# A change to a kernel

A Trainium2 kernel in raw Bass for eight cores. Each change is traced through the code before it is run; then its result is given, and at the end why.

## The reference

~~~python
import math
import jax, jax.numpy as jnp
from jax import lax
import numpy as np
D_MODEL = 1024
BATCH = 16
SEQ = 2048
DEPTH = 1
DEC_BATCH = 8
DEC_SEQ = 2048
PAST_LEN = 128
N_HEADS = 8
HEAD_DIM = 64
V_HEAD_DIM = 2 * HEAD_DIM
QK_WIDTH = 2 * N_HEADS * HEAD_DIM
V_WIDTH = N_HEADS * V_HEAD_DIM
N_FOURIER_GROUPS = 4
FOURIER_GROUP = 128
FOURIER_WIDTH = N_FOURIER_GROUPS * FOURIER_GROUP
IN_WIDTH = 2 * QK_WIDTH + V_WIDTH + FOURIER_WIDTH
N_BRANCHES = 2
D_FF = 4 * D_MODEL
ROPE_THETA = 10000.0
Q_BLOCK = 128
EPS = 1e-6
LAMBDA_STD = 0.1
kernel_name = "gated_diffattn_fnet_encoder"
def rmsnorm(x, g):
    xf = x.astype(jnp.float32)
    y = xf * lax.rsqrt(jnp.mean(xf * xf, axis=-1, keepdims=True) + EPS)
    return (y * g.astype(jnp.float32)).astype(x.dtype)
def rope(x):
    S, Dh = x.shape[2], x.shape[3]
    half = Dh // 2
    freqs = ROPE_THETA ** (-jnp.arange(half, dtype=jnp.float32) * 2.0 / Dh)
    ang = jnp.arange(S, dtype=jnp.float32)[:, None] * freqs[None, :]
    cos, sin = jnp.cos(ang), jnp.sin(ang)
    xf = x.astype(jnp.float32)
    x1, x2 = xf[..., :half], xf[..., half:]
    out = jnp.concatenate([x1 * cos - x2 * sin, x2 * cos + x1 * sin], axis=-1)
    return out.astype(x.dtype)
def diff_attention(q, k, v, lam):
    B, H2, S, Dh = q.shape
    nb = S // Q_BLOCK
    qb = q.reshape(B, H2, nb, Q_BLOCK, Dh).transpose(2, 0, 1, 3, 4)
    scale = Dh ** -0.5
    def block(qblk):
        s = jnp.einsum('bhqd,bhkd->bhqk', qblk, k, preferred_element_type=jnp.float32) * scale
        p = jax.nn.softmax(s, axis=-1).reshape(B, N_HEADS, 2, Q_BLOCK, S)
        a = p[:, :, 0] - lam * p[:, :, 1]
        return jnp.einsum('bhqk,bhkd->bhqd', a.astype(v.dtype), v)
    o = lax.map(block, qb)
    return o.transpose(1, 2, 0, 3, 4).reshape(B, N_HEADS, S, V_HEAD_DIM)
def encoder_layer(x, lambda_init, g_mix, w_in, g_q, g_k, lam_q1, lam_k1, lam_q2, lam_k2,
                  g_sub, w_attn_br, w_four_br, w_gate, b_gate, w_out, g_mlp, w_up, w_down):
    B, S, _ = x.shape
    h = rmsnorm(x, g_mix)
    proj = h @ w_in
    q, k, v, f = jnp.split(proj, [QK_WIDTH, 2 * QK_WIDTH, 2 * QK_WIDTH + V_WIDTH], axis=-1)
    q = rmsnorm(q.reshape(B, S, 2 * N_HEADS, HEAD_DIM), g_q).transpose(0, 2, 1, 3)
    k = rmsnorm(k.reshape(B, S, 2 * N_HEADS, HEAD_DIM), g_k).transpose(0, 2, 1, 3)
    q, k = rope(q), rope(k)
    v = v.reshape(B, S, N_HEADS, V_HEAD_DIM).transpose(0, 2, 1, 3)
    lam = (jnp.exp(jnp.sum(lam_q1.astype(jnp.float32) * lam_k1.astype(jnp.float32)))
           - jnp.exp(jnp.sum(lam_q2.astype(jnp.float32) * lam_k2.astype(jnp.float32)))
           + lambda_init)
    o = diff_attention(q, k, v, lam)
    o = rmsnorm(o, g_sub) * (1.0 - lambda_init)
    o = o.transpose(0, 2, 1, 3).reshape(B, S, V_WIDTH)
    attn_out = o @ w_attn_br
    fg = f.reshape(B, S, N_FOURIER_GROUPS, FOURIER_GROUP).astype(jnp.float32)
    fr = jnp.real(jnp.fft.fft2(fg, axes=(1, 3), norm='ortho')).astype(x.dtype)
    four_out = fr.reshape(B, S, FOURIER_WIDTH) @ w_four_br
    gates = jax.nn.sigmoid((h @ w_gate + b_gate).astype(jnp.float32)).astype(x.dtype)
    gates = gates.reshape(B, S, N_BRANCHES, D_MODEL)
    mixed = gates[:, :, 0] * attn_out + gates[:, :, 1] * four_out
    x = x + mixed @ w_out
    h2 = rmsnorm(x, g_mlp)
    u = jnp.square(jax.nn.relu(h2 @ w_up))
    return x + u @ w_down
def setup_inputs(seed: int = 0) -> dict:
    key = jax.random.key(seed)
    ks = jax.random.split(key, 20)
    f32 = jnp.float32
    def nrm(k, shape, scale):
        return jax.random.normal(k, shape, f32) * scale
    def gain(k, shape):
        return 1.0 + 0.02 * jax.random.normal(k, shape, f32)
    L = DEPTH
    return {
        "x_prompt": jax.random.normal(ks[0], (BATCH, SEQ, D_MODEL), f32),
        "x_sample": jax.random.normal(ks[1], (DEC_BATCH, DEC_SEQ, D_MODEL), f32),
        "g_mix": gain(ks[2], (L, D_MODEL)),
        "w_in": nrm(ks[3], (L, D_MODEL, IN_WIDTH), D_MODEL ** -0.5),
        "g_q": gain(ks[4], (L, HEAD_DIM)),
        "g_k": gain(ks[5], (L, HEAD_DIM)),
        "lam_q1": nrm(ks[6], (L, HEAD_DIM), LAMBDA_STD),
        "lam_k1": nrm(ks[7], (L, HEAD_DIM), LAMBDA_STD),
        "lam_q2": nrm(ks[8], (L, HEAD_DIM), LAMBDA_STD),
        "lam_k2": nrm(ks[9], (L, HEAD_DIM), LAMBDA_STD),
        "g_sub": gain(ks[10], (L, V_HEAD_DIM)),
        "w_attn_br": nrm(ks[11], (L, V_WIDTH, D_MODEL), V_WIDTH ** -0.5),
        "w_four_br": nrm(ks[12], (L, FOURIER_WIDTH, D_MODEL), FOURIER_WIDTH ** -0.5),
        "w_gate": nrm(ks[13], (L, D_MODEL, N_BRANCHES * D_MODEL), D_MODEL ** -0.5),
        "b_gate": nrm(ks[14], (L, N_BRANCHES * D_MODEL), 0.02),
        "w_out": nrm(ks[15], (L, D_MODEL, D_MODEL), D_MODEL ** -0.5),
        "g_mlp": gain(ks[16], (L, D_MODEL)),
        "w_up": nrm(ks[17], (L, D_MODEL, D_FF), D_MODEL ** -0.5),
        "w_down": nrm(ks[18], (L, D_FF, D_MODEL), D_FF ** -0.5),
    }
def reference(x_prompt, x_sample, g_mix, w_in, g_q, g_k, lam_q1, lam_k1, lam_q2, lam_k2,
              g_sub, w_attn_br, w_four_br, w_gate, b_gate, w_out, g_mlp, w_up, w_down):
    yp, ys = x_prompt, x_sample
    for l in range(DEPTH):
        lambda_init = 0.8 - 0.6 * math.exp(-0.3 * l)
        params = (g_mix[l], w_in[l], g_q[l], g_k[l], lam_q1[l], lam_k1[l], lam_q2[l], lam_k2[l],
                  g_sub[l], w_attn_br[l], w_four_br[l], w_gate[l], b_gate[l], w_out[l],
                  g_mlp[l], w_up[l], w_down[l])
        yp = encoder_layer(yp, lambda_init, *params)
        ys = encoder_layer(ys, lambda_init, *params)
    return (yp, ys)
~~~

## The kernel

This version passes the check below. Parts that the changes do not touch are left out, as marked.

~~~python
import math
from contextlib import ExitStack
import numpy as np
import ml_dtypes
import concourse.bass as bass
import concourse.mybir as mybir
from concourse.bass_utils import run_bass_kernel_spmd
F32 = mybir.dt.float32
BF16 = mybir.dt.bfloat16
AF = mybir.ActivationFunctionType
ALU = mybir.AluOpType
AX = mybir.AxisListType
N_CORES = 8
SEQ = 2048
# ... lines 15 to 17 left out
NTC = SEQ // 512
# ... lines 19 to 22 left out
class Instr:
    __slots__ = ("eng", "fn", "deps", "is_dma", "sem", "target", "signal")
    def __init__(self, eng, fn, is_dma=False):
        self.eng = eng
# ... lines 27 to 59 left out
    def op(self, eng, fn, reads=(), writes=()):
# ... lines 61 to 64 left out
    def dma(self, eng, fn, slot, reads=(), writes=()):
# ... lines 66 to 129 left out
NPAIR = 14
O_P = 0
# ... lines 132 to 137 left out
O_H2T = 45568
# ... lines 139 to 141 left out
O_UT = 58880
# ... lines 143 to 151 left out
P_QK = (43008, 45056)
P_T0, P_T1 = 43008, 50688
P_TB = 83456
P_COS, P_SIN = 54784, 75264
LAG = 2
GATE_AT = 150
NSLOT = 166
def ovc(lo, n):
    return [("ov", c) for c in range(lo // CELL, (lo + n + CELL - 1) // CELL)]
def build_program(nseq, debug=False):
# ... lines 162 to 178 left out
    dft_d = din("dft", [2, 128, 4096], BF16)
# ... lines 180 to 183 left out
    wb_g = dscr("wb_g", [4, 128, 4096], BF16)
# ... lines 185 to 192 left out
    h_d = dscr("h_s", [128, 16384], BF16)
    fr_d = dscr("fr_s", [2, 128, 4, SEQ], BF16)
    with ExitStack() as st:
# ... lines 196 to 200 left out
        vecs = sb("vecs", [128, 36], F32)
        lams = sb("lams", [128, 4, 64], F32)
        sm = sb("sm", [128, 32], F32)
        nyq = sb("nyq", [128, 16], BF16)
        ycn = sb("ycn", [128, 4], BF16)
        ov = sb("ov", [128, OVN], BF16)
        ident, blk, rotm, ones, onesm, ccm, nscm, sel1, sel2 = [cmat[:, i, :] for i in range(9)]
        gm, gmlp, bg = vecs[:, 0:8], vecs[:, 8:16], vecs[:, 16:32]
        gq, gk, gsub = vecs[:, 32:33], vecs[:, 33:34], vecs[:, 34:35]
        epsc = sm[:, 0:1]
# ... lines 211 to 216 stand in the diff
            return ov[:, lo:lo + n].bitcast(F32)
        def bank(i):
            return pall[:, i, :]
        def bres(i):
            return ("bank", i)
        def MM(out, lhsT, rhs, start, stop, reads, writes, tp=None):
            if tp is None:
                P.op("pe", lambda e: e.matmul(out, lhsT=lhsT, rhs=rhs, start=start, stop=stop), reads, writes)
            else:
                P.op("pe", lambda e: e.matmul(out, lhsT=lhsT, rhs=rhs, start=start, stop=stop, tile_position=tp), reads, writes)
        def TR(out, in_, reads, writes):
            P.op("pe", lambda e: e.transpose(out, in_, ident), reads + ["cmat"], writes)
        def ACT(out, in_, func, reads, writes, bias=None, scale=None, accum_out=None):
            kw = {}
            if bias is not None:
                kw["bias"] = bias
            if scale is not None:
                kw["scale"] = scale
            if accum_out is not None:
                kw["accum_out"] = accum_out
            P.op("act", lambda e: e.activation(out=out, in_=in_, func=func, **kw), reads, writes)
        def TT(out, in0, in1, op, reads, writes, eng="dve"):
            P.op(eng, lambda e: e.tensor_tensor(out=out, in0=in0, in1=in1, op=op), reads, writes)
        def STT(out, in0, scalar, in1, op0, op1, reads, writes, eng="dve"):
            P.op(eng, lambda e: e.scalar_tensor_tensor(out=out, in0=in0, scalar=scalar, in1=in1, op0=op0, op1=op1), reads, writes)
        def TS1(out, in0, scalar1, op0, reads, writes, eng="dve"):
            P.op(eng, lambda e: e.tensor_scalar(out=out, in0=in0, scalar1=scalar1, scalar2=None, op0=op0), reads, writes)
        def TS2(out, in0, scalar1, scalar2, op0, op1, reads, writes, eng="dve"):
            P.op(eng, lambda e: e.tensor_scalar(out=out, in0=in0, scalar1=scalar1, scalar2=scalar2, op0=op0, op1=op1), reads, writes)
        def CP(out, in_, reads, writes, eng="dve"):
# ... lines 247 to 252 left out
        def DMA(q, out, in_, slot, reads, writes):
            P.dma(q, lambda e: e.dma_start(out=out, in_=in_), slot, reads=reads, writes=writes)
# ... lines 255 to 266 left out
        def conv(dst, src, res, late=None):
            sl = ("cv", ncv[0])
            ncv[0] += 1
            fn = lambda: DMA("pool", dst, src, sl, [], [res])
            if late is None:
# ... lines 272 to 274 left out
        late_list = []
        def conv_qk(n, after):
            hp, w = n // 2, n % 2
            d = wb_qk[hp].rearrange("p (w k n) -> p w k n", w=2, k=8)
            DMA("pool", d[:, w], w_in_r[:, :, w * 1024 + hp * 256:w * 1024 + (hp + 1) * 256], ("cvq", n), after, [("wqk", hp, w)])
        for jp in range(4):
            d = wb_g[jp].rearrange("p (w k n) -> p w k n", w=2, k=8)
            for w in range(2):
                conv(d[:, w], w_gate_r[:, :, w * 1024 + jp * 256:w * 1024 + (jp + 1) * 256], ("wg", jp, w), late_list)
        for ch in range(2):
            conv(wb_at[ch].rearrange("p (k n) -> p k n", k=8), w_attn_r[:, :, ch * 512:(ch + 1) * 512], ("wat", ch), late_list)
        conv(wb_fo.rearrange("p (k n) -> p k n", k=4), w_four_r, ("wfo",), late_list)
        for ch in range(2):
            conv(wb_out[ch].rearrange("p (k n) -> p k n", k=8), w_out_r[:, :, ch * 512:(ch + 1) * 512], ("wout", ch), late_list)
        for fg in range(8):
            conv(wb_up[fg].rearrange("p (k n) -> p k n", k=8), w_up_r[:, :, fg * 512:(fg + 1) * 512], ("wup", fg), late_list)
        for ch in range(2):
            for o in range(4):
                conv(wb_down[ch * 4 + o].rearrange("p (f n) -> p f n", f=8), w_down_r[:, o * 8:(o + 1) * 8, ch * 512:(ch + 1) * 512],
                     ("wdown", ch * 4 + o), late_list)
        for c, c0 in ((0, 2048), (2, 3072), (1, 2560)):
            conv(wb_vf[c].rearrange("p (k n) -> p k n", k=8), w_in_r[:, :, c0:c0 + 512], ("wvf", c), late_list)
# ... lines 297 to 309 stand in the diff
        def rms_rstd(ss_col, rs_col, reads, tagw):
            ACT(sm[:, rs_col:rs_col + 1], sm[:, ss_col:ss_col + 1], AF.Ln, reads + ["sm_eps"], [tagw + "ln"], bias=epsc, scale=1.0 / DM)
            ACT(sm[:, rs_col:rs_col + 1], sm[:, rs_col:rs_col + 1], AF.Exp, [tagw + "ln"], [tagw], scale=-0.5)
        cur = [0]
        events = {}
        def at(slot, fn):
            assert slot >= cur[0], (slot, cur[0])
            events.setdefault(slot, []).append(fn)
# ... lines 318 to 321 left out
        def wadd(key, src, ncols, reads, q, view=None):
            windex[key] = len(wlist)
            wlist.append((src, ncols, reads, q, view))
        def wchunk_fill(s, qc):
            for ch in range(2):
                wadd((s, qc, "at", ch), wb_at[ch], 4096, [("wat", ch)], "sp")
            wadd((s, qc, "fo"), wb_fo, 4096, [("wfo",)], "sp")
            for ch in range(2):
                wadd((s, qc, "out", ch), wb_out[ch], 4096, [("wout", ch)], "sp")
            for fg in range(8):
# ... lines 332 to 350 stand in the diff
            if i < 3:
                return
            while any(r not in P.writer for r in reads):
                late_list.pop(0)()
            b = i % NRING
            lo = O_RING + b * 4096
            dst = ovb(lo, ncols)
            if view is not None:
                dst = dst.rearrange(view[0], **view[1])
            DMA(q, dst, src, ("ring", b, q), reads, [("ring", b)])
        def wpump():
            while wnext[0] < len(wlist):
                i = wnext[0]
                if i >= NRING and wrel.get(i - NRING, 1 << 30) > cur[0] - LAG:
# ... lines 365 to 369 left out
        def wuse(key):
            i = windex[key]
            while wnext[0] <= i:
                j = wnext[0]
                assert j < NRING or (j - NRING) in wrel, (key, j)
                wissue(j)
                wnext[0] += 1
            return O_RING + (i % NRING) * 4096, [("ring", i % NRING)]
        def wdone(key):
            wrel[windex[key]] = cur[0]
        fill = [None, 0.0]
        def run_fill(credit):
            while fill[0] is not None and credit > 0:
                try:
                    c = next(fill[0])
                except StopIteration:
                    fill[0] = None
                    fill[1] = 0.0
                    return 0.0
                credit -= c
                fill[1] -= c
            return credit
        bcnt = [0]
        def nb():
            b = bcnt[0] % 8
            bcnt[0] += 1
            return b
        fcnt = [0]
        def fb():
# ... lines 399 to 405 stand in the diff
            for j in range(8):
                if j % 4 == 0:
                    wlo, wr = wuse((s, qc, "at", j // 4))
                bA = fb()
                for hh in range(8):
                    MM(bank(bA), ovb(wlo + hh * 512 + (j % 4) * 128, 128), ovb(oto + hh * 512, 512), hh == 0, hh == 7,
                       ovc(oto + hh * 512, 512) + wr, [bres(bA)])
                    if hh == 3:
                        yield 4
                o_s0 = O_UT + j * 2048
                TT(ovf(o_s0, 1024), bank(bA), ovf(o_s0, 1024), ALU.mult, [bres(bA)] + ovc(o_s0, 1024), ovc(o_s0, 1024))
                if j % 4 == 3:
                    wdone((s, qc, "at", j // 4))
                yield 4
            DMA("pool", ovf(O_X1, 8192).rearrange("p (t d) -> p t d", t=4), x_d[r0:r0 + 512, :].rearrange("(t p) d -> p t d", p=128),
                "x1", [], ovc(O_X1, 8192))
            wlo, wr = wuse((s, qc, "fo"))
            for j in range(8):
                bB = fb()
                for g in range(4):
                    MM(bank(bB), ovb(wlo + g * 1024 + j * 128, 128), ovb(O_FRC + g * 512, 512), g == 0, g == 3,
                       ovc(O_FRC + g * 512, 512) + wr, [bres(bB)])
                o_s0, o_s1 = O_UT + j * 2048, O_UT + j * 2048 + 1024
                TT(ovf(o_s1, 1024), bank(bB), ovf(o_s1, 1024), ALU.mult, [bres(bB)] + ovc(o_s1, 1024), ovc(o_s1, 1024))
                TT(ovb(O_MIX + j * 512, 512), ovf(o_s0, 1024), ovf(o_s1, 1024), ALU.add, ovc(o_s0, 2048), ovc(O_MIX + j * 512, 512))
                yield 4
            wdone((s, qc, "fo"))
# ... lines 433 to 452 left out
            for tt in range(4):
                for ch in range(2):
                    wlo, wr = wo[ch]
# ... lines 456 to 462 left out
                    TT(ovf(xo, 1024), bank(b), ovf(xo, 1024), ALU.add, [bres(b)] + ovc(xo, 1024), ovc(xo, 1024))
                    if tt == 3:
                        wdone((s, qc, "out", ch))
                    yield 4
                d_norm(tt)
                if tt >= 1:
                    d_tr(tt - 1)
                    yield 2
            yield 16
            d_tr(3)
            yield 6
            for fg in range(8):
                wlo, wr = wuse((s, qc, "up", fg))
                for f4 in range(4):
                    f = fg * 4 + f4
                    b = fb()
                    for k in range(8):
                        MM(bank(b), ovb(wlo + k * 512 + f4 * 128, 128),
                           ovb(O_H2T, 4096).rearrange("p (t k c) -> p t k c", t=4, k=8)[:, :, k, :], k == 0, k == 7,
                           ovc(O_H2T, 4096) + wr, [bres(b)])
                        if k == 3:
                            yield 4
                    rl = O_RL + (f % 4) * 512
                    if f % 2 == 0:
                        ACT(ovb(rl, 512), bank(b), AF.Relu, [bres(b)], ovc(rl, 512))
                    else:
                        TS1(ovb(rl, 512), bank(b), 0.0, ALU.max, [bres(b)], ovc(rl, 512))
                    TT(ovb(O_UT + f * 512, 512), ovb(rl, 512), ovb(rl, 512), ALU.mult, ovc(rl, 512), ovc(O_UT + f * 512, 512))
# ... lines 491 to 496 stand in the diff
                    for o in range(4):
                        wlo, wr = wuse((s, qc, "down", ch * 4 + o))
                        for f8 in range(8):
                            f = o * 8 + f8
                            MM(bank(b), ovb(O_UT + f * 512 + tt * 128, 128), ovb(wlo + f8 * 512, 512), f == 0, f == 31,
                               ovc(O_UT + f * 512, 512) + wr, [bres(b)])
                            if f8 == 3:
                                yield 4
                        if tt == 3:
                            wdone((s, qc, "down", ch * 4 + o))
                        if o < 3:
                            yield 4
                    xo = O_X1 + tt * 2048 + ch * 1024
                    TT(ovf(xo, 1024), bank(b), ovf(xo, 1024), ALU.add, [bres(b)] + ovc(xo, 1024), ovc(xo, 1024))
                    yield 4
# ... lines 512 to 517 stand in the diff
            DMA("sp", ovb(O_KD[i], 2048), k_d[h], ("kd", i), [("ks", h)], ovc(O_KD[i], 2048))
        def load_v(h):
# ... lines 520 to 532 stand in the diff
            it = slot_item(i)
            if it is None:
                return
            kind, h, kt = it
            sl, bi = i % 2, h % 2
            if kind == "u":
                for m in range(2):
                    rows = slice(64 * m, 64 * m + 64)
                    MM(bank(2 * sl + m), ov[rows, O_KD[bi] + kt * 128:O_KD[bi] + (kt + 1) * 128], ov[rows, O_QD[bi]:O_QD[bi] + 512], True, True,
                       ovc(O_KD[bi] + kt * 128, 128) + ovc(O_QD[bi], 512), [bres(2 * sl + m)])
            elif kind == "c":
                for part in range(2):
                    for m, sel in ((0, sel1), (1, sel2)):
                        rows = slice(64 * m, 64 * m + 64)
                        MM(bank(2 * sl + m), sel[rows, :], ov[rows, O_LH + part * 512:O_LH + part * 512 + 512], part == 0, part == 1,
                           ovc(O_LH + part * 512, 512) + ["cmat"], [bres(2 * sl + m)])
            else:
                ms_mm(2 * sl)
        def ms_mm(b):
            MM(bank(b), onesm, ovb(O_SQ, 512), True, False, ovc(O_SQ, 512) + ["cmat"], [bres(b)])
            MM(bank(b), onesm, ovb(O_E, 512), False, True, ovc(O_E, 512) + ["cmat"], [bres(b)])
# ... lines 554 to 561 stand in the diff
                return
            kind, h, kt = it
            sl = i % 2
            if kind == "u":
                lo = plo(gp0 + 8 * h + kt // 2)
                u = kt % 2
                ACT(ovb(lo, 2048).rearrange("p (m u c) -> p m u c", m=2, u=2)[:, :, u, :], pall[:, 2 * sl:2 * sl + 2, :], AF.Exp,
                    [bres(2 * sl), bres(2 * sl + 1)], ovc(lo + u * 512, 512) + ovc(lo + 1024 + u * 512, 512), scale=0.125)
            elif kind == "c":
                ACT(ovf(O_L1, 2048).rearrange("p (m c) -> p m c", m=2), pall[:, 2 * sl:2 * sl + 2, :], AF.Ln,
                    [bres(2 * sl), bres(2 * sl + 1)], ovc(O_L1, 2048))
                TT(ovf(O_L2, 1024), ovf(O_L1, 1024), ovf(O_L2, 1024), ALU.subtract, ovc(O_L1, 2048), ovc(O_L2, 1024))
            else:
                ms_act(2 * sl)
        def sums(gp, j):
            lo = plo(gp)
            for g in range(4):
                MM(pall[32 * g:32 * g + 32, B_S, :], ones[:, 0:32], ovb(lo + g * 512, 512), j == 0, j == 7,
                   ovc(lo + g * 512, 512) + ["cmat"], [bres(B_S)], tp=(0, 32 * g))
        def cstep(step):
            if step == 0:
                CP(ovb(O_LH, 512), bank(B_S), [bres(B_S)], ovc(O_LH, 512))
                TT(ovb(O_LH + 512, 512), bank(B_S), ovb(O_LH, 512), ALU.subtract, [bres(B_S)] + ovc(O_LH, 512), ovc(O_LH + 512, 512))
            else:
                ACT(ovf(O_L2, 1024), ovf(O_L2, 1024), AF.Exp, ovc(O_L2, 1024), ovc(O_L2, 1024))
                TS1(ovb(O_C, 1024).rearrange("p (u c) -> p u c", u=2), ovf(O_L2, 1024).unsqueeze(1).to_broadcast([128, 2, 512]), neglam, ALU.mult,
                    ovc(O_L2, 1024) + ["neglam"], ovc(O_C, 1024))
                ACT(ovb(O_E, 512), ovf(O_L1, 1024), AF.Exp, ovc(O_L1, 1024) + ["sm_lneps"], ovc(O_E, 512), bias=lneps, scale=2.0)
        def comb(gp):
# ... lines 591 to 593 left out
        def pv(h, gp, j):
            lo = plo(gp)
            for u in range(2):
                kt = 2 * j + u
                MM(bank(B_O), ovb(O_V[h % 2] + kt * 128, 128), ovb(lo + u * 512, 512), kt == 0, kt == 15,
                   ovc(O_V[h % 2], 2048) + ovc(lo + u * 512, 512), [bres(B_O)])
        def fin(h, qc, step):
            if step == 0:
                CP(ovf(O_OB, 1024), bank(B_O), [bres(B_O)], ovc(O_OB, 1024))
            elif step == 1:
                TT(ovb(O_SQ, 512), ovf(O_OB, 1024), ovf(O_OB, 1024), ALU.mult, ovc(O_OB, 1024), ovc(O_SQ, 512), eng="pool")
            else:
                lo = O_OT[qc % 2] + h * 512
                STT(ovb(lo, 512), ovf(O_OB, 1024), gsub8, ovf(O_RS, 1024), ALU.mult, ALU.mult,
                    ovc(O_OB, 1024) + ovc(O_RS, 1024) + ["gsub8"], ovc(lo, 512))
        gbanks = (6, 7, 0, 1, 2, 3)
        def gate_tile(s, qc, g):
            j, gi = g // 2, g % 2
            wlo, wr = wuse((s, qc, "g", j // 2))
            b = gbanks[g % 6]
            for k in range(8):
                MM(bank(b), ovb(wlo + gi * 2048 + k * 256 + (j % 2) * 128, 128),
                   ovb(O_H2T, 4096).rearrange("p (t k c) -> p t k c", t=4, k=8)[:, :, k, :], k == 0, k == 7,
                   ovc(O_H2T, 4096) + wr, [bres(b)])
            lo = O_UT + g * 1024
            ACT(ovf(lo, 1024), bank(b), AF.Sigmoid, [bres(b), "vecs"], ovc(lo, 1024), bias=bg[:, 8 * gi + j:8 * gi + j + 1], scale=1.0)
            if g % 4 == 3:
                wdone((s, qc, "g", j // 2))
        def run_events():
# ... lines 623 to 676 stand in the diff
                    it = slot_item(i - 3) if i >= 3 else None
                    if it is not None and it[0] == "u":
                        sums(gp0 + 8 * it[1] + it[2] // 2, it[2] // 2)
                wpump()
                cur[0] += 1
        def x_at(s, t):
            return 49664 + t * 2048 if s > 0 and t < 2 else P_X[t % 3]
        def hb_at(s, t):
            return (53760, 43520)[t] if s > 0 and t < 2 else P_HB[t % 2]
        def x_load(s, t):
            lo = x_at(s, t)
            DMA("sp", ovf(lo, 2048), x_d[s * SEQ + t * 128:s * SEQ + (t + 1) * 128, :], ("xa", lo), [], ovc(lo, 2048))
        def a0_norm(s, t):
            i = t % 2
            lo, hl = x_at(s, t), hb_at(s, t)
            xa, c_xa = ovf(lo, 2048), ovc(lo, 2048)
            hb, c_hb = ovb(hl, 1024), ovc(hl, 1024)
            ACT(hb, xa, AF.Square, c_xa, c_hb + [("ssx", i)], accum_out=sm[:, 10 + i:11 + i])
            rms_rstd(10 + i, 12 + i, [("ssx", i)], "rsx%d" % i)
            TS1(hb, xa, sm[:, 12 + i:13 + i], ALU.mult, c_xa + ["rsx%d" % i], c_hb)
        def prep(s):
            def rope_load():
                DMA("sp", ovf(P_COS, 4096), rope_d[:, 0, :], "cos", [], ovc(P_COS, 4096))
                DMA("sp", ovf(P_SIN, 4096), rope_d[:, 1, :], "sin", [], ovc(P_SIN, 4096))
# ... lines 701 to 729 left out
            def proj(t, c):
                wlo, wr = wuse((s, "vf", c))
                if s == 0:
                    i = windex[(s, "vf", c)]
                    wr = wr + [("ringh", i, 0), ("ringh", i, 1)]
# ... lines 735 to 781 left out
            for t in range(NT):
                if t + 2 < NT:
                    a0_norm(s, t + 2)
                    if t + 5 < NT:
                        x_load(s, t + 5)
# ... lines 787 to 801 left out
                elif t < 12:
                    proj(t, 0)
                    proj(t, 2)
                    proj(t, 1)
                elif t == 15:
                    for c in (0, 2, 1):
                        for t4 in range(12, 16):
                            proj(t4, c)
                        wdone((s, "vf", c))
                        cur[0] += LAG
# ... lines 812 to 818 stand in the diff
                        conv_qk(n, ovc(P_HT + t * 1024, 1024))
                cur[0] += 1
            cur[0] += LAG
            wpump()
            O_YC, O_YS, O_WS = 47104, 47616, 48128
# ... lines 824 to 831 stand in the diff
                yield 1
                CP(ycn[:, :], pall[:, bn, 0:4], [bres(bn)], ["ycn"])
                yield 2
                for g in range(4):
                    MM(pall[:, bn2, g:g + 1], ccm, ycn[:, g:g + 1], True, True, ["ycn", "cmat"], [bres(bn2)])
                for g in range(4):
                    CP(frT[:, g, 1024:1025], pall[:, bn2, g:g + 1], [bres(bn2)], frc(g, 1024, 1))
                yield 1
                for rnd in (1, 0):
# ... lines 841 to 847 stand in the diff
                            if rnd == 1:
                                srcs = ((2, y), (4 if y == 0 else 3, 1 - y))
                                for i, (a, tab) in enumerate(srcs):
                                    for t in range(4):
                                        MM(bank(b), ovb(u_at(a, t) + g * 128, 128), ovb(wlo + tab * 2048 + t * 512, 512), i == 0 and t == 0, i == 1 and t == 3,
                                           ovc(u_at(a, t), 512) + wr, [bres(b)])
                                        if t % 2 == 1:
                                            yield 2
                            else:
                                for cl in range(2):
                                    for t in range(4):
                                        MM(pall[:, b, cl * 256:(cl + 1) * 256], ovb(u_at(cl, t) + g * 128, 128),
                                           ovb(wlo + cl * 2048 + y * 1024 + t * 256, 256), t == 0, t == 3, ovc(u_at(cl, t), 512) + wr, [bres(b)])
                                    yield 2
                            if y == 0:
                                CP(ovb(O_YC, 512), bank(b), [bres(b)], ovc(O_YC, 512), eng="act")
                            else:
                                CP(ovb(O_YS, 512), bank(b), [bres(b)], ovc(O_YS, 512), eng="dve")
                        yield 3
                        MM(bank(6), ccm, ovb(O_YC, 512), True, True, ovc(O_YC, 512) + ["cmat"], [bres(6)])
                        MM(bank(7), nscm, ovb(O_YS, 512), True, True, ovc(O_YS, 512) + ["cmat"], [bres(7)])
                        CP(ovf(O_WS, 1024), bank(7), [bres(7)], ovc(O_WS, 1024), eng="act")
# ... lines 870 to 872 left out
                        if rnd == 1:
                            TT(frT[:, g, 1:2048:4], bank(6), ws, ALU.add, rd, wrc)
                            yield 2
                            TT(frT[:, g, 2047:0:-4], bank(6), ws, ALU.subtract, rd, wrc)
# ... lines 877 to 897 left out
            def stA(n):
                h, which, tc = n // 8, (n // 4) % 2, n % 4
                wlo, wr = wuse((s, "qk", h // 2))
# ... lines 901 to 916 left out
            def stD(n):
                o_rs = o_rs_[n % 4]
                ACT(ovf(o_rs, 1024), bank(bs_[n]), AF.Ln, [bres(bs_[n]), "sm_eps"], ovc(o_rs, 1024), bias=epsc, scale=1.0)
                ACT(ovf(o_rs, 1024), ovf(o_rs, 1024), AF.Exp, ovc(o_rs, 1024), ovc(o_rs, 1024), scale=-0.5)
            def stE(n):
                gvec = gq if (n // 4) % 2 == 0 else gk
                o_rs, o_xn = o_rs_[n % 4], o_xn_[n % 2]
                STT(ovb(o_xn, 512), bank(bz_[n]), gvec, ovf(o_rs, 1024), ALU.mult, ALU.mult,
                    [bres(bz_[n]), "vecs"] + ovc(o_rs, 1024), ovc(o_xn, 512))
                o_t1 = o_t1_[n % 2]
                ca, cr = cosT(n % 4)
                TT(ovf(o_t1, 1024), ovb(o_xn, 512), ca, ALU.mult, ovc(o_xn, 512) + cr, ovc(o_t1, 1024), eng="pool")
            def stF(n):
# ... lines 930 to 932 left out
                MM(bank(br), rotm, ovb(o_xn, 512), True, True, ovc(o_xn, 512) + ["cmat"], [bres(br)])
            def stG(n):
                tc = n % 4
                dst = P_QK[(n // 4) % 2] + tc * 512
                o_rs, o_xn, o_t1 = o_rs_[n % 4], o_xn_[n % 2], o_t1_[n % 2]
                sa, sr = sinT(tc)
                TT(ovf(o_rs, 1024), bank(br_[n]), sa, ALU.mult, [bres(br_[n])] + sr, ovc(o_rs, 1024))
                TT(ovb(dst, 256), ovf(o_t1, 512), ovf(o_rs, 512), ALU.add, ovc(o_t1, 1024) + ovc(o_rs, 1024), ovc(dst, 512))
                TT(ovb(dst + 256, 256), ovf(o_t1 + 512, 512), ovf(o_rs + 512, 512), ALU.add,
                   ovc(o_t1, 1024) + ovc(o_rs, 1024), ovc(dst, 512), eng="pool")
            def qk_store(n):
                h, which = n // 8, (n // 4) % 2
# ... lines 945 to 951 stand in the diff
                while dft is not None and dcr > 0:
                    c = next(dft, None)
                    if c is None:
                        dft = None
                    else:
                        dcr -= c
                if tau < NU:
# ... lines 959 to 974 left out
                    conv_qk(4 + tau // 8, ovc(P_PREP, 256))
                elif s == 0 and late_list and tau % 6 == 3:
                    late_list.pop(0)()
                if tau == 28:
                    load_qk(0, 0)
                if tau == 36:
                    load_qk(1, 0)
# ... lines 982 to 999 stand in the diff
            wpump()
            cur[0] += 1
        assert not events and wnext[0] == len(wlist)
        yres = [("y", s, tc) for s in range(nseq) for tc in range(NTC)]
        P.op("sp", lambda e: None, yres, [])
        P.op("pool", lambda e: None, yres, [])
        P.emit()
    return nc
def _consts():
# ... lines 1009 to 1043 left out
    dft = np.stack([
# ... lines 1045 to 1051 left out
_CACHE = {}
def _run(xs, weights, nseq, debug=False):
    if "consts" not in _CACHE:
        _CACHE["consts"] = _consts()
    cmat, rope, dft, nyq = _CACHE["consts"]
# ... lines 1057 to 1061 left out
    vecs = np.zeros((128, 36), np.float32)
# ... lines 1063 to 1065 left out
    vecs[:, 32] = np.tile(g_q, 2)
    vecs[:, 33] = np.tile(g_k, 2)
    vecs[:, 34] = g_sub
    lams = np.ascontiguousarray(np.broadcast_to(np.stack([lq1, lk1, lq2, lk2])[None], (128, 4, 64))).astype(np.float32)
# ... lines 1070 to 1094 left out
~~~

## The check

Each version is built for the chip and then run in the instruction-level simulator with its race detector on. The run must end, and the outputs must be finite and agree with the reference within bounds. A version can fail by a data race, a semaphore race, a deadlock, NaN or inf, wrong values, a read of memory that it has not written, or a refusal by the build. The simulator fills memory that was never written with NaN and refuses most reads of bytes that still belong to an earlier tile.

## Change 1, to the kernel above

~~~diff
--- before.py
+++ after.py
@@ -211,6 +211,7 @@
         lneps = sm[:, 3:4]
         neglam = sm[:, 1:2]
         gsub8 = sm[:, 2:3]
+        nbg = lams[:, 0, 0:16]
         def ovb(lo, n):
             return ov[:, lo:lo + n]
         def ovf(lo, n):
@@ -297,13 +298,14 @@
         P.op("dve", lambda e: e.memset(epsc, EPS), [], ["sm_eps"])
         P.op("dve", lambda e: e.memset(lneps, math.log(EPS)), [], ["sm_lneps"])
         lt = ovf(0, 256)
-        TT(lt[:, 0:64], lams[:, 0, :], lams[:, 1, :], ALU.mult, ["lams"], ovc(0, 256))
+        TT(lt[:, 0:64], lams[:, 0, :], lams[:, 1, :], ALU.mult, ["lams"], ovc(0, 256) + ["nbg"])
         TT(lt[:, 64:128], lams[:, 2, :], lams[:, 3, :], ALU.mult, ["lams"], ovc(0, 256))
         P.op("dve", lambda e: e.reduce_sum(out=sm[:, 4:5], in_=lt[:, 0:64], axis=AX.X), ovc(0, 256), ["sm_l0"])
         P.op("dve", lambda e: e.reduce_sum(out=sm[:, 5:6], in_=lt[:, 64:128], axis=AX.X), ovc(0, 256), ["sm_l1"])
         ACT(sm[:, 6:8], sm[:, 4:6], AF.Exp, ["sm_l0", "sm_l1"], ["sm_e"])
         TT(sm[:, 8:9], sm[:, 7:8], sm[:, 6:7], ALU.subtract, ["sm_e"], ["sm_d"])
         P.op("dve", lambda e: e.tensor_scalar_add(out=neglam, in0=sm[:, 8:9], scalar1=-LAMBDA_INIT), ["sm_d"], ["neglam"])
+        TS1(nbg, bg, -1.0, ALU.mult, ["vecs", "sm_l0", "sm_l1"], ["nbg"])
         P.op("dve", lambda e: e.tensor_scalar_mul(out=gsub8, in0=gsub, scalar1=1.0 - LAMBDA_INIT), ["vecs"], ["gsub8"])
         gm_bc = gm.unsqueeze(2).to_broadcast([128, 8, 128])
         gmlp_bc = gmlp.unsqueeze(2).to_broadcast([128, 8, 128])
@@ -332,19 +334,26 @@
                 wadd((s, qc, "up", fg), wb_up[fg], 4096, [("wup", fg)], "sp")
             for i in range(8):
                 wadd((s, qc, "down", i), wb_down[i], 4096, [("wdown", i)], "sp")
+        def wgates(s, qc):
+            for jp in range(4):
+                wadd((s, qc, "g", jp), wb_g[jp], 4096, [("wg", jp, 0), ("wg", jp, 1)], "sp")
         for s in range(nseq):
             for c in (0, 2, 1):
                 wadd((s, "vf", c), wb_vf[c], 4096, [("wvf", c)], "sp")
-            wadd((s, "dft"), dft_d[1], 4096, [], "sp")
+            if s > 0:
+                wadd((s, "dft"), dft_d[1], 4096, [], "sp")
             for hp in range(4):
                 wadd((s, "qk", hp), wb_qk[hp], 4096, [("wqk", hp, 0), ("wqk", hp, 1)], "sp")
-            for qc in range(NTC):
-                if qc > 0:
-                    wchunk_fill(s, qc - 1)
-                elif s > 0:
-                    wchunk_fill(s - 1, NTC - 1)
-                for jp in range(4):
-                    wadd((s, qc, "g", jp), wb_g[jp], 4096, [("wg", jp, 0), ("wg", jp, 1)], "sp")
+            if s == 0:
+                wadd((s, "dft"), dft_d[1], 4096, [], "sp")
+                wgates(0, 0)
+            else:
+                wchunk_fill(s - 1, NTC - 1)
+            for qc in range(1, NTC):
+                if s > 0 or qc > 1:
+                    wgates(s, qc - 1)
+                wchunk_fill(s, qc - 1)
+            wgates(s, NTC - 1)
         wchunk_fill(nseq - 1, NTC - 1)
         def wissue(i):
             src, ncols, reads, q, view = wlist[i]
@@ -399,7 +408,39 @@
             b = 6 + fcnt[0] % 2
             fcnt[0] += 1
             return b
-        def chunk_fill(s, qc):
+        state = {"up": True, "dft": False}
+        def gate_fill(s, qc, g0=0, g1=16):
+            eq = 4.5 * 16 / (g1 - g0)
+            def g_late(j):
+                lo = O_UT + j * 2048
+                P_ = ovc(lo, 2048)
+                ACT(ovf(lo, 2048), ovf(lo, 2048), AF.Ln, P_, P_, bias=1.0)
+                ACT(ovf(lo, 2048), ovf(lo, 2048), AF.Exp, P_, P_, scale=-1.0)
+            for g in range(g0, g1):
+                j, gi = g // 2, g % 2
+                wlo, wr = wuse((s, qc, "g", j // 2))
+                b = fb()
+                for k in range(8):
+                    MM(bank(b), ovb(wlo + gi * 2048 + k * 256 + (j % 2) * 128, 128),
+                       ovb(O_H2T, 4096).rearrange("p (t k c) -> p t k c", t=4, k=8)[:, :, k, :], k == 0, k == 7,
+                       ovc(O_H2T, 4096) + wr, [bres(b)])
+                    if k == 3:
+                        yield eq
+                lo = O_UT + g * 1024
+                ACT(ovf(lo, 1024), bank(b), AF.Exp, [bres(b), "nbg"], ovc(lo, 1024), bias=nbg[:, 8 * gi + j:8 * gi + j + 1], scale=-1.0)
+                TS1(ovf(lo, 1024), ovf(lo, 1024), 1e30, ALU.min, ovc(lo, 1024), ovc(lo, 1024), eng="pool")
+                if g % 4 == 3:
+                    wdone((s, qc, "g", j // 2))
+                yield eq
+                if g % 2 == 1 and g >= g0 + 3:
+                    g_late(j - 1)
+            g_late(g1 // 2 - 1)
+        def chunk_fill(s, qc, gates):
+            state["up"] = False
+            if gates:
+                yield from gate_fill(s, qc, 8 if s == 0 and qc == 0 else 0)
+            else:
+                assert qc == NTC - 1
             r0 = s * SEQ + qc * 512
             oto = O_OT[qc % 2]
             DMA("sp", ovb(O_FRC, 2048).rearrange("p (g t) -> p g t", g=4), fr_d[s % 2, :, :, qc * 512:(qc + 1) * 512], "frc", [("frd", s % 2)], ovc(O_FRC, 2048))
@@ -491,6 +532,7 @@
                     if f4 == 3:
                         wdone((s, qc, "up", fg))
                     yield 4
+            state["up"] = True
             for ch in range(2):
                 for tt in range(4):
                     b = fb()
@@ -512,6 +554,7 @@
             DMA("pool", y_d[r0:r0 + 512, :].rearrange("(t p) d -> p t d", p=128),
                 ovf(O_X1, 8192).rearrange("p (t d) -> p t d", t=4), "yst", ovc(O_X1, 8192), [("y", s, qc)])
         FILL_COST = 8 * 12 + 64 + 6 + 16 + 6 + 256 + 256
+        GATE_COST = 144
         def load_qk(h, qc):
             i = h % 2
             DMA("sp", ovb(O_QD[i], 512), q_d[h][:, qc * 512:(qc + 1) * 512], ("qd", i), [("qs", h)], ovc(O_QD[i], 512))
@@ -520,13 +563,14 @@
             i = h % 2
             DMA("sp", ovb(O_V[i], 2048), v_d[h].rearrange("p k d -> p (k d)"), ("v", i), [("vs", h // 4)], ovc(O_V[i], 2048))
         B_S, B_O = 4, 5
+        NH = 8 * NTC
         def slot_item(i):
             h, u = i // 18, i % 18
             if u == 4:
-                return ("c", h - 1, 0) if 1 <= h <= 8 else None
+                return ("c", h - 1, 0) if 1 <= h <= NH else None
             if u == 5:
-                return ("m", h - 2, 0) if 2 <= h <= 8 else None
-            if h >= 8:
+                return ("m", h - 2, 0) if 2 <= h <= NH else None
+            if h >= NH:
                 return None
             return ("u", h, u if u < 4 else u - 2)
         def prod(i):
@@ -554,8 +598,9 @@
         def ms_act(b):
             ACT(ovf(O_RS, 1024), bank(b), AF.Ln, [bres(b)], ovc(O_RS, 1024))
             ACT(ovf(O_RS, 1024), ovf(O_RS, 1024), AF.Exp, ovc(O_RS, 1024), ovc(O_RS, 1024), scale=-0.5)
+        early = [i * 2048 for i in range(8)] + [O_UT + i * 2048 for i in range(6)]
         def plo(gp):
-            return O_P + (gp % NPAIR) * 2048
+            return early[gp % NPAIR] if gp < 32 else O_P + (gp % NPAIR) * 2048
         def cons(i, gp0):
             it = slot_item(i)
             if it is None:
@@ -623,54 +668,76 @@
             for fn in events.pop(cur[0], ()):
                 fn()
         pairs = [0]
-        def attention(s, qc):
+        def attention(s, dft):
             base = cur[0]
             gp0 = pairs[0]
-            pairs[0] += 64
-            for h in range(8):
-                b = base + 18 * h
-                if h >= 1:
-                    at(b + 5, lambda h=h: load_v(h))
-                if h + 1 < 8 and h >= 1:
-                    at(b, lambda h=h: load_qk(h + 1, qc))
+            pairs[0] += 8 * NH
+            for H in range(NH):
+                b = base + 18 * H
+                qc, h = H // 8, H % 8
+                last = H == NH - 1
+                if H >= 1:
+                    at(b + 5, lambda H=H: load_v(H % 8))
+                    if H + 1 < NH:
+                        at(b, lambda H=H: load_qk((H + 1) % 8, (H + 1) // 8))
                 at(b + 20, lambda: cstep(0))
                 at(b + 24, lambda: cstep(1))
                 for j in range(8):
-                    gp = gp0 + 8 * h + j
-                    t = b + 25 + ((5 * j) // 4 if h < 7 else j)
+                    gp = gp0 + 8 * H + j
+                    t = b + 25 + (j if last else (5 * j) // 4)
                     at(t, lambda gp=gp: comb(gp))
                     at(t + 2, lambda h=h, gp=gp, j=j: pv(h, gp, j))
-                if h < 7:
+                if not last:
                     steps = ((0, 37), (1, 38), (2, 42))
                 else:
                     steps = ((0, 35), (1, 36), (2, 42))
                     at(b + 40, lambda: (ms_mm(B_O), ms_act(B_O)))
                 for stp, dt in steps:
-                    at(b + dt, lambda h=h, stp=stp: fin(h, qc, stp))
-            at(base + 128, lambda: DMA("sp", ovb(O_H2T, 4096), h_d[:, qc * 4096:(qc + 1) * 4096], "hc", [("hd",)], ovc(O_H2T, 4096)))
-            if qc + 1 < NTC:
-                at(base + 127, lambda: load_qk(0, qc + 1))
-                at(base + 146, lambda: load_qk(1, qc + 1))
-                at(base + 147, lambda: load_v(0))
-            elif s + 1 < nseq:
-                at(base + 143, lambda: (x_load(s + 1, 0), x_load(s + 1, 1)))
-                at(base + 159, lambda: a0_norm(s + 1, 0))
-                at(base + 162, lambda: a0_norm(s + 1, 1))
+                    at(b + dt, lambda h=h, stp=stp, qc=qc: fin(h, qc, stp))
+            def h_load(qc):
+                assert state["up"] and (s > 0 or state["dft"])
+                DMA("sp", ovb(O_H2T, 4096), h_d[:, qc * 4096:(qc + 1) * 4096], "hc", [("hd",)], ovc(O_H2T, 4096))
+            for qc in range(NTC):
+                at(base + 144 * qc + (78 if s == 0 and qc == 0 else 128), lambda qc=qc: h_load(qc))
+            base3 = base + 144 * (NTC - 1)
+            if s + 1 < nseq:
+                at(base3 + 143, lambda: (x_load(s + 1, 0), x_load(s + 1, 1)))
+                at(base3 + 159, lambda: a0_norm(s + 1, 0))
+                at(base3 + 162, lambda: a0_norm(s + 1, 1))
             prod(0)
             prod(1)
             credit = 0.0
-            for i in range(NSLOT):
+            for i in range(144 * (NTC - 1) + NSLOT):
+                qc = min(i // 144, NTC - 1)
+                li = i - 144 * qc
+                end = GATE_AT - 1 if qc == NTC - 1 else 143
+                first = s == 0 and qc == 0
                 cons(i, gp0)
                 run_events()
-                if i < GATE_AT:
-                    if late_list and i % 11 == 0:
+                if li == 0 and qc > 0:
+                    assert fill[0] is None
+                    fill[0] = chunk_fill(s, qc - 1, True)
+                    fill[1] = float(FILL_COST + GATE_COST)
+                    credit = 0.0
+                if first and li == 0:
+                    fill[0], fill[1] = dft, 1e6
+                if first and li == 72:
+                    assert fill[0] is None
+                    state["dft"] = True
+                if first and li == 91:
+                    fill[0], fill[1], credit = gate_fill(0, 0, 0, 8), float(GATE_COST), 0.0
+                if li <= end:
+                    if late_list and li % 11 == 0:
                         late_list.pop(0)()
-                    if fill[0] is not None and i >= 4:
-                        credit = run_fill(credit + fill[1] / max(1, GATE_AT - 1 - i) if i < GATE_AT - 1 else 1e9)
+                    if fill[0] is not None and (li >= 4 or qc > 0):
+                        if first and li < 72:
+                            credit = run_fill(credit + 2.4)
+                        else:
+                            credit = run_fill(credit + fill[1] / max(1, end - li) if li < end else 1e9)
                 else:
-                    if i == GATE_AT:
+                    if li == GATE_AT:
                         assert fill[0] is None
-                    gate_tile(s, qc, i - GATE_AT)
+                    gate_tile(s, qc, li - GATE_AT)
                 if i % 2 == 1:
                     prod(i + 1)
                     prod(i + 2)
@@ -812,7 +879,8 @@
                         wpump()
                 vdone(t)
                 if t == 5:
-                    DMA("sp", ovb(P_TB, 4096), dft_d[0], "tb", [], ovc(P_TB, 4096))
+                    if s > 0:
+                        DMA("sp", ovb(P_TB, 4096), dft_d[0], "tb", [], ovc(P_TB, 4096))
                     rope_load()
                 if s == 0 and t in (3, 9):
                     for n in ((0, 1) if t == 3 else (2, 3)):
@@ -824,8 +892,11 @@
             frT = ovb(P_FR, 8192).rearrange("p (g t) -> p g t", g=4)
             def frc(g, lo, n):
                 return ovc(P_FR + g * 2048 + lo, n)
+            tb = P_TB if s > 0 else P_QK[0]
             def dft_gen():
                 bn, bn2 = 6, 7
+                if s == 0:
+                    DMA("sp", ovb(tb, 4096), dft_d[0], "tb", [], ovc(tb, 4096))
                 for g in range(4):
                     for t in range(4):
                         MM(pall[:, bn, g:g + 1], ovb(u_at(0, t) + g * 128, 128), nyq[:, 0:1], t == 0, t == 3, ovc(u_at(0, t), 512) + ["nyq"], [bres(bn)])
@@ -841,7 +912,7 @@
                     if rnd == 1:
                         wlo, wr = wuse((s, "dft"))
                     else:
-                        wlo, wr = P_TB, ovc(P_TB, 4096)
+                        wlo, wr = tb, ovc(tb, 4096)
                     for g in range(4):
                         for y in range(2):
                             b = 6 + y
@@ -945,7 +1016,7 @@
                 i = (n // 4) % 2
                 dd, nm = (q_d, "qs") if which == 0 else (k_d, "ks")
                 DMA("sp", dd[h], ovb(P_QK[i], 2048), ("qkst", i), ovc(P_QK[i], 2048), [(nm, h)])
-            dft = dft_gen()
+            dft = dft_gen() if s > 0 else None
             dcr = 0.0
             for tau in range(NU + 3):
                 dcr += 2.6
@@ -982,18 +1053,16 @@
                 wpump()
                 cur[0] += 1
             assert dft is None
+            return dft_gen() if s == 0 else None
         for s in range(nseq):
-            prep(s)
-            for qc in range(NTC):
-                if qc == 0:
-                    load_v(0)
-                attention(s, qc)
-                if qc + 1 == NTC:
-                    while events:
-                        run_events()
-                        cur[0] += 1
-                fill[0] = chunk_fill(s, qc)
-                fill[1] = float(FILL_COST)
+            dft = prep(s)
+            load_v(0)
+            attention(s, dft)
+            while events:
+                run_events()
+                cur[0] += 1
+            fill[0] = chunk_fill(s, NTC - 1, False)
+            fill[1] = float(FILL_COST)
         while fill[0] is not None:
             run_events()
             run_fill(8.0)
~~~

### Trace

1. The hunks in order.
   - `nbg` aliases `lams[:, 0, 0:16]`. The first lambda product also writes name "nbg", and a TS1 fills `nbg` with -bg.
   - The weight list is reordered: for s=0, dft goes after the qk entries, and gates still precede their chunk's fill.
   - `gate_fill` builds the sigmoid from Exp, a Pool min, Ln and Exp in O_UT. `chunk_fill` takes `gates`, and `state` is added.
   - `NH = 8 * NTC` = 32 heads run as one sequence. `early` relocates pair slots for gp < 32.
   - `attention` covers four chunks. The s=0 DFT runs as a fill in its slots, with its table at P_QK[0] and banks 6 and 7.
   - `prep` returns the generator, and the driver loop is shortened.

2. Can `nbg` overwrite `lams` before its readers finish? The only reader of row 0 is the first TT, whose writes now include "nbg". The TS1 writes "nbg" and also reads "sm_l0", whose producer reads that TT's result. It reads "vecs" for `bg`. Every byte is written before the Exp, which lists "nbg". Operands are fp32 [128,16]; Closed.

3. Is the gate value right? Exp with scale -1 and bias -b gives e^-(x+b). The min bounds it at 1e30, Ln with bias 1.0 gives ln(1+e), and Exp with scale -1 gives 1/(1+e). The min runs on Pool over SBUF, not PSUM, which is legal. The Trainium skill's ScalarE page allows an immediate bias, though how the builder realises 1.0 is not printed. `g_late` trips: for g0=0, g1=16, g=3 does j=0, g=5 does j=1, g=15 does j=6, and the tail does j=7. For 0..8, g=7 does 2 and the tail does 3. For 8..16, g=11 does 4 and the tail does 7. Each j is transformed once, after both of its halves.

4. Does list order match use? For s=0: vf, qk0..3, dft, gates 0, fill 0, gates 1, fill 1, gates 2, fill 2, gates 3. Use: prep takes vf and qk, slots 0..71 take dft, slots 91..143 take jp 0 and 1, the next chunk takes jp 2 and 3 then the fill. For s>0: vf, dft, qk, fill(s-1,3), gates 0, fill 0 and on; attention consumes the old fill first. They match.

5. Can qk entries be prefetched before their conversion? At s=0, index 3 is now qk0 and index 5 is qk2, one earlier than before. `wissue` would pop `late_list` until "wqk" has a writer, and `conv_qk` is not in that list; an empty list would stop the build. n=0..3 are converted at t=3 and t=9, the others at tau steps. Whether `wpump` holds back an unconverted entry lies in left-out lines 365 to 369, and NRING is unprinted. This remains a build risk.

6. Head sequence across a chunk boundary. `load_qk(H+1)` at 18H targets the buffer of H-1, whose last `prod` was emitted by slot 18H-1. `load_v(H)` at b+5 targets V of H-2, whose last pv is at b(H-2)+25+8+2 = b(H)-1. Parity survives `H % 8` because 8 is even. The "m" item for H sits at b+41, issued at the end of b+39 after fin step 1 at b+38; fin step 2 is at b+42. Last head H=31: b=558, "c" at slot 580, step 2 at 600, beyond 598 slots but drained by `while events`.

7. Does the fill read O_OT before head 7 writes it? Head 7 of a chunk finishes at 126+42 = 168, slot 24 of the next chunk. The fill has 844 units over 143 slots, about 5.90 a slot. Gates consume 144 units. Through slot 23 the credit is at most about 141.7, under 144, so the attn matmuls cannot start. At slot 24 `run_events` precedes `run_fill`; the first piece reads heads 0..3, and heads 4..7 come with the next resume. The 8..16 half also costs 144 (16 yields of 9). Tight, yet ordered.

8. H2T lifetime. `up` finishes after 444+144 = 588 of 844 units, near slot 100; `h_load` at 128 asserts it. Last chunk: near slot 104 of 149. For s>0, qc=0, 444 of 700 falls well before 128. First chunk: `h_load` at 78, DFT ended by 72 (asserted), so YC/YS/WS at 47104..49152 are dead by then. H2T of chunk 0 is still intact in chunk 1 until 144+128.

9. Pair slots. Indices 0..7 are the same addresses in both schemes; 8..13 lie at 58880..71168 early and 16384..28672 later. Equal index means equal or dead storage, so gp and gp+14 conflict no more than before. Does `gate_fill(0,0,0,8)` at slot 91 hit live pairs in 58880..67072? The last early pair with index >= 8 is gp 27, head 3, j=3, pv at 54+25+3+2 = 84. It is dead by 91. gp 32 starts at slot 72, after the DFT's last emission.

10. DFT fill length. Credit is 2.4 × 68 = 163.2 through slot 71. Visible yields: rnd 1 has 16+3+2 per g, rnd 0 has 8+3, with about 4 first: at least 132, plus unseen ones in 877 to 897. Room exists; the old path allowed about 174. An overrun would hit the assert at li 72.

11. DFT storage against attention. The table at 43008..47104 replaces staged q/k; cell names order the write after the `qk_store` reads. Addresses of `u_at`, P_FR, O_L1, O_SQ, O_E and the rest are left out, so disjointness cannot be shown. `early` keeps to 0..16384 and part of O_UT, avoiding 16384..28672, consistent with U or FR living there. An overlap would appear as wrong values or NaN, since cells order accesses.

12. Banks. Attention uses 0..3, 4 and 5; DFT and fills use 6 and 7, in sequence. `gate_tile` starts at li 150 after `assert fill[0] is None`. Matmul groups in bank 6 or 7 complete one after another, so no start flag clears an open group.

13. Weighing: no traced line breaks. The riskiest new access is the fill's read of O_OT head 7, closed by the 144-unit gate cost and `run_events` before `run_fill`. Remaining doubt is hidden layout (wrong values or NaN) and the early qk prefetch (build). The forecast is a pass.

Verdict before the run: it passes the check (chance of passing: 75 in 100).

### Result

The version passed the check. It also gave the right result on a Trainium2 chip.

## Why change 1 passed

A near version produced NaN or inf:

~~~text
NonfiniteError: sb_ov has 148 nan elements, 0.225830078125%
~~~

From that version to this one:

~~~diff
--- before.py
+++ after.py
@@ -410,5 +410,6 @@
             return b
         state = {"up": True, "dft": False}
-        def gate_fill(s, qc):
+        def gate_fill(s, qc, g0=0, g1=16):
+            eq = 4.5 * 16 / (g1 - g0)
             def g_late(j):
                 lo = O_UT + j * 2048
@@ -416,5 +417,5 @@
                 ACT(ovf(lo, 2048), ovf(lo, 2048), AF.Ln, P_, P_, bias=1.0)
                 ACT(ovf(lo, 2048), ovf(lo, 2048), AF.Exp, P_, P_, scale=-1.0)
-            for g in range(16):
+            for g in range(g0, g1):
                 j, gi = g // 2, g % 2
                 wlo, wr = wuse((s, qc, "g", j // 2))
@@ -425,5 +426,5 @@
                        ovc(O_H2T, 4096) + wr, [bres(b)])
                     if k == 3:
-                        yield 4.5
+                        yield eq
                 lo = O_UT + g * 1024
                 ACT(ovf(lo, 1024), bank(b), AF.Exp, [bres(b), "nbg"], ovc(lo, 1024), bias=nbg[:, 8 * gi + j:8 * gi + j + 1], scale=-1.0)
@@ -431,12 +432,14 @@
                 if g % 4 == 3:
                     wdone((s, qc, "g", j // 2))
-                yield 4.5
-                if g % 2 == 1 and g >= 3:
+                yield eq
+                if g % 2 == 1 and g >= g0 + 3:
                     g_late(j - 1)
-            g_late(7)
+            g_late(g1 // 2 - 1)
         def chunk_fill(s, qc, gates):
             state["up"] = False
             if gates:
-                yield from gate_fill(s, qc)
+                yield from gate_fill(s, qc, 8 if s == 0 and qc == 0 else 0)
+            else:
+                assert qc == NTC - 1
             r0 = s * SEQ + qc * 512
             oto = O_OT[qc % 2]
@@ -714,7 +717,6 @@
                 if li == 0 and qc > 0:
                     assert fill[0] is None
-                    g = s > 0 or qc > 1
-                    fill[0] = chunk_fill(s, qc - 1, g)
-                    fill[1] = float(FILL_COST + (GATE_COST if g else 0))
+                    fill[0] = chunk_fill(s, qc - 1, True)
+                    fill[1] = float(FILL_COST + GATE_COST)
                     credit = 0.0
                 if first and li == 0:
@@ -724,5 +726,5 @@
                     state["dft"] = True
                 if first and li == 91:
-                    fill[0], fill[1], credit = gate_fill(0, 0), float(GATE_COST), 0.0
+                    fill[0], fill[1], credit = gate_fill(0, 0, 0, 8), float(GATE_COST), 0.0
                 if li <= end:
                     if late_list and li % 11 == 0:
~~~

The tight place is the read of O_OT by the first attn matmuls of a chunk's fill. The fill of chunk 0 starts at slot 144. Head 7 reaches O_OT only at its `(2, 42)` step, 126+42 = slot 168, and head 6 at slot 150. The cells order accesses only as they are emitted, so a matmul emitted earlier reads whatever lay there before.

`yield from gate_fill(s, qc, 8 if s == 0 and qc == 0 else 0)` keeps it right. 144 units of gates come first, and at 844/143, about 5.90 a slot, they last through slot 23 (slot 167). At slot 168 `run_events` precedes `run_fill`.

The near version called `chunk_fill(s, qc - 1, g)` with `g` false for s=0, qc=1, after all 16 gates had run from slot 91. Its fill, at 700/143, about 4.9 of credit in its first slot against a first piece of 4, emitted the reads of heads 0 to 7 in slot 144 itself, before heads 6 and 7 existed. 148 NaN at 0.2258 % means 65536 elements, exactly a [128, 512] operand such as `ovb(oto + hh * 512, 512)`. That rate is near what old fp32 data read as bf16 would give, so the bytes are likely prep leftovers; the message names no instruction. The rule, that a read must be emitted after its producer, comes from the code.

The trace in hindsight. The forecast was right. Step 7 decided it: it asked whether the fill reads head 7 early, and closed it with 144 units against about 141.7 of credit through slot 23. Recounted, 31 pieces of 4.5 make 139.5, so the 32nd ends at 144 in slot 23, and heads 0 to 3 are read at slot 24, heads 4 to 7 at 25. With pieces of 9 it also ends at 144. The last sentence of step 8 is false: `up` in the fill of chunk 0 reads the normalised second input from O_H2T, so that fill overwrites chunk 0's H2T well before slot 144+128. It does no harm, because gates 8 to 15 come first in the same fill. Steps 5, 10 and 11 rested on left-out lines: whether `wpump` holds back unconverted qk entries, the unseen DFT yields with the "about 174" of the old path, and the addresses of `u_at` and P_FR. The pass shows that these broke nothing in the checked run.

To carry over. When a consumer is emitted by a credit-paced generator while its producers are emitted by slot, compute the slot at which its first read is emitted against the last producer's slot. Repeat this for every variant that drops or halves the work placed in front.
